# A change to a kernel

A Trainium2 kernel in Tile. Each change is traced through the code before it is run; then its result is given, and at the end why.

## The inputs

From the reference program:

~~~python
D_MODEL = 1024
BATCH = 1
SEQ = 2048
DEPTH = 1
DEC_BATCH = 8
DEC_SEQ = 16
PAST_LEN = 1024
CHUNK = 64
D_CONV = D_MODEL // 2
D_ATTN = D_MODEL - D_CONV
N_HEADS = 8
HEAD_DIM = D_ATTN // N_HEADS
CONV_WIDTH = 31
D_FF = -(-8 * D_MODEL // (3 * 256)) * 256
IN_COLS = 2 * D_CONV + 3 * D_ATTN + N_HEADS
Q_BLOCK = 128
EPS = 1e-6
NEG_INF = -1e30
kernel_name = 'hybrid_conformer_conv_fox_adaln_step'
_drawn_inputs = setup_inputs
def setup_inputs(seed: int = 0) -> dict:
    key = jax.random.key(seed)
    ks = jax.random.split(key, 24)
    def nrm(k, shape, scale):
        return jax.random.normal(k, shape, jnp.float32) * scale
    L = DEPTH
    return {
        'x_prompt': nrm(ks[0], (BATCH, SEQ, D_MODEL), 1.0),
        'x_sample': nrm(ks[1], (DEC_BATCH, DEC_SEQ, D_MODEL), 1.0),
        'cache_k': nrm(ks[2], (L, DEC_BATCH, PAST_LEN, N_HEADS, HEAD_DIM), 1.0),
        'cache_v': nrm(ks[3], (L, DEC_BATCH, PAST_LEN, N_HEADS, HEAD_DIM), 1.0),
        'cache_logf': jax.nn.log_sigmoid(2.0 + nrm(ks[4], (L, DEC_BATCH, PAST_LEN, N_HEADS), 1.0)),
        'state_conv': nrm(ks[5], (L, DEC_BATCH, CONV_WIDTH - 1, D_CONV), 0.5),
        'c_prompt': nrm(ks[6], (BATCH, D_MODEL), 1.0),
        'c_sample': nrm(ks[7], (DEC_BATCH, D_MODEL), 1.0),
        'w_ada': nrm(ks[8], (L, D_MODEL, 6 * D_MODEL), D_MODEL ** -0.5),
        'b_ada': nrm(ks[9], (L, 6 * D_MODEL), 0.02),
        'norm1_g': 1.0 + nrm(ks[10], (L, D_MODEL), 0.02),
        'w_in': nrm(ks[11], (L, D_MODEL, IN_COLS), D_MODEL ** -0.5),
        'b_f': 2.0 + nrm(ks[12], (L, N_HEADS), 0.5),
        'q_norm_g': 1.0 + nrm(ks[13], (L, N_HEADS, HEAD_DIM), 0.02),
        'k_norm_g': 1.0 + nrm(ks[14], (L, N_HEADS, HEAD_DIM), 0.02),
        'conv_w': nrm(ks[15], (L, CONV_WIDTH, D_CONV), CONV_WIDTH ** -0.5),
        'conv_b': nrm(ks[16], (L, D_CONV), 0.02),
        'conv_ln_g': 1.0 + nrm(ks[17], (L, D_CONV), 0.02),
        'conv_ln_b': nrm(ks[18], (L, D_CONV), 0.02),
        'w_out': nrm(ks[19], (L, D_MODEL, D_MODEL), D_MODEL ** -0.5),
        'norm2_g': 1.0 + nrm(ks[20], (L, D_MODEL), 0.02),
        'w_gate': nrm(ks[21], (L, D_MODEL, D_FF), D_MODEL ** -0.5),
        'w_up': nrm(ks[22], (L, D_MODEL, D_FF), D_MODEL ** -0.5),
        'w_down': nrm(ks[23], (L, D_FF, D_MODEL), D_FF ** -0.5),
    }
def setup_inputs(seed=0):
    import zlib
    import numpy as np
    out = dict(_drawn_inputs(seed))
    spreads = {}
    factors = {'norm1_g': 2.95,
     'q_norm_g': 8.0,
     'k_norm_g': 3.02,
     'conv_b': 6.087,
     'conv_ln_g': 8.0,
     'conv_ln_b': 8.0,
     'norm2_g': 4.48,
     'cache_logf': 2.792}
    for name, (base, spread) in spreads.items():
        noise = np.random.default_rng([zlib.crc32(name.encode()), seed]).standard_normal(out[name].shape)
        drawn = base * np.exp(spread * noise) if base else spread * noise
        out[name] = __import__('jax').numpy.asarray(drawn.astype(out[name].dtype))
    for name, factor in factors.items():
        out[name] = (out[name] * factor).astype(out[name].dtype)
    return out
~~~

## The kernel

This version passes the check below. Parts that the changes do not touch are left out, as marked.

~~~python
from contextlib import ExitStack, contextmanager
import concourse.bass as bass
import concourse.tile as tile
from concourse import mybir
F32 = mybir.dt.float32
F32R = mybir.dt.float32r
BF16 = mybir.dt.bfloat16
I32 = mybir.dt.int32
AF = mybir.ActivationFunctionType
ALU = mybir.AluOpType
AX = mybir.AxisListType
PSUM = bass.MemoryType.PSUM
DRAM = bass.MemoryType.DRAM
P = 128
D = 1024
CB = D // P
T = 2048
NTP = T // P
# ... lines 19 to 21 left out
QS = 16
# ... lines 23 to 25 left out
PAST = 1024
# ... lines 27 to 31 left out
EPS = 1e-6
NEG = -1e30
NB = 384
BLOCKS1 = [(b, min(b + NB, TT)) for b in range(0, TT, NB)]
CHUNKS = [(0, 384), (384, 768), (768, 1152), (1152, 1536), (1536, 1920), (1920, 2048), (2048, 2176)]
HALVES = [(0, 368), (368, 736), (736, 1096), (1096, 1456), (1456, 1816), (1816, 2176)]
NW = 368
PAIRS = [(HALVES[i][0], HALVES[i][1] - HALVES[i][0]) for i in (0, 2, 4)]
# ... lines 40 to 62 left out
def weave(*items):
    live = [[g, max(1, n), 0] for g, n in items]
    while live:
        it = min(live, key=lambda x: (x[2] + 0.5) / x[1])
        try:
            next(it[0])
# ... lines 69 to 71 left out
def drain(gen):
    for _ in gen:
        pass
def newton_rsqrt(nc, y, t, v, steps, pin=lambda ins: None):
    for _ in range(steps):
        pin(nc.vector.scalar_tensor_tensor(t, y, -0.5, y, ALU.mult, ALU.mult))
        pin(nc.vector.tensor_tensor(t, t, v, ALU.mult))
        pin(nc.vector.scalar_tensor_tensor(y, t, 1.5, y, ALU.add, ALU.mult))
def rsqrt(nc, pool, v, tag):
# ... lines 81 to 83 left out
    nc.vector.tensor_scalar(y.bitcast(I32), v.bitcast(I32), 1, None, ALU.arith_shift_right)
    nc.vector.tensor_scalar(y.bitcast(I32), y.bitcast(I32), -1, 0x5F3759DF, ALU.mult, ALU.add)
    newton_rsqrt(nc, y, t, v, 3)
    return y
def sample_view(ap):
    return ap.rearrange("p (s q) -> p s q", s=NS)
def per_stream(ap):
    return ap.unsqueeze(2).broadcast_to([P, NS, QS])
class Layer:
    def __init__(self, tc, a):
        self.tc, self.nc, self.a = tc, tc.nc, a
    def pool(self, name, bufs, **kw):
        return self.tc.tile_pool(name=name, bufs=bufs, reuse_waits="tile", **kw)
    def bank(self, tag, name, shape=(P, 512)):
        return self.ps.tile(list(shape), F32, tag=tag, name=name, bufs=BANKS[tag])
    def wide(self, name, dt=F32R, shape=(P, D)):
        return self.big.tile(list(shape), dt, tag="W", name=name)
    def pin(self, ins):
        if self.pinned is not None:
            self.after(ins, self.pinned)
        self.pinned = ins
    def tables(self, name, last):
        self.after(self.nc.scalar.preload_act_table_set(name), last)
    def after(self, ins, last):
        self.tc.add_manual_dep(
            ins.ins, last.ins.name,
            mybir.DependencyInfo(mybir.DependencyClass.NoSync, mybir.DependencyReason.DATA), reason="order")
    def run(self, stop=99):
        tc = self.tc
        self.pinned = None
        self.LZ = ExitStack()
        with ExitStack() as ctx:
            d = self.dram = ctx.enter_context(tc.tile_pool(name="dram", bufs=1, space=DRAM))
            self.keep = ctx.enter_context(self.pool(name="keep", bufs=1))
            self.LB = ExitStack()
            self.big = self.LB.enter_context(self.pool(name="big", bufs=16, side="right"))
            self.ps = ctx.enter_context(self.pool(name="ps", bufs=1, space=PSUM))
            self.h_d = d.tile([P, CB, TT], F32, name="h_d")
            self.u_d = d.tile([P, 4, HIST + T], F32, name="u_d")
            self.y_d = d.tile([P, 4, TT], F32, name="y_d")
            self.q_d = d.tile([H, P, T], F32, name="q_d")
            self.k_d = d.tile([H, P + 2, T], F32, name="k_d")
# ... lines 126 to 131 stand in the diff
            self.bias_d = d.tile([NS * H, QS, PAST + QS], F32, name="bias_d")
            self.qs_d = d.tile([P, NP, P], F32, name="qs_d")
            self.open_input()
            self.load_constants()
            with ExitStack() as c1:
                self.project_u_v(c1)
            if stop > 1:
                self.project_q_k()
            if stop > 2:
                with ExitStack() as c2:
                    self.attention(c2)
                self.out_projection(stop)
                return
            else:
                while self.todo:
                    self.parts(9, TT)
                self.conv_part(999, TT)
            for st in (self.LZ, self.LC, self.RS, self.R, self.L, self.LB):
                st.close()
    def load_constants(self, later=False):
        nc, c, a = self.nc, self.cst, self.a
        def load(name, shape, pool=c):
            t = pool.tile(shape, F32, name=name)
            (nc.sync if later else nc.gpsimd).dma_start(t, a[name])
            return t
        if later:
            self.n2T = load("n2T", [P, CB])
            self.tri = load("tri", [P, P])
            self.cpar = load("cpar", [P, 4, CW + 3], self.keep)
            self.gain = load("gain", [P, 2, NP])
            self.hsum = load("hsum", [P, 2, 32])
            self.himask = load("himask", [P, 1])
            nc.gpsimd.tensor_scalar(self.gain[:, 0, :], self.gain[:, 0, :], HD ** -0.5, 0.0, ALU.mult, ALU.add)
            return
        self.ident = load("ident", [P, P])
        self.sum32 = load("sum32", [P, 32])
        self.bT = load("bT", [P, 48])
        self.n1T = load("n1T", [P, CB])
        self.mod = [self.keep.tile([P, CB, 9], F32, name=f"mod{i}") for i in range(6)]
        self.logf = c.tile([P, NT, H], F32, name="logf")
        self.off = c.tile([P, 5, H], F32, name="off")
        self.ones = c.tile([P, P], F32, name="ones")
        nc.vector.memset(self.ones, 1.0)
        self.mean = c.tile([P, P], F32, name="mean")
        nc.vector.memset(self.mean, 1.0 / (32 * DC))
    def silu_c(self, sp):
        nc = self.nc
        cT = sp.tile([P, CB, 9], F32, name="cT", bufs=1)
        nc.sync.dma_start(cT, self.a["cT"])
        self.sT = self.cst.tile([P, CB, 32], F32, name="sT")
        nc.vector.memset(self.sT, 0.0)
        sg = sp.tile([P, CB, 9], F32, name="sgc", bufs=1)
        nc.scalar.activation(sg, cT, AF.Sigmoid)
        nc.vector.tensor_tensor(self.sT[:, :, 0:9], cT, sg, ALU.mult)
    def ada_load(self, i, c, ws):
        for v, w in zip(i, ws):
            self.nc.sync.dma_start(w, self.a["w_ada"][v * CB + c].rearrange("p k m -> p (k m)"))
        return ws
    def ada(self, i, c, ws, sp, pm):
        nc, a = self.nc, self.a
        for n in range(len(i)):
            for k in range(CB):
# ... lines 194 to 198 left out
        nc.scalar.copy(m[:, :w], pm[:, :w])
        for n, v in enumerate(i):
            o = pm[:, 256 + 32 * n:256 + 32 * n + 9]
            nc.tensor.matmul(o, m[:, n * P:(n + 1) * P], self.sum32[:, 0:9], start=True, stop=True)
            b = self.bT[:, v * CB + c:v * CB + c + 1]
            dst = self.mod[v][:, c, :]
# ... lines 205 to 207 left out
    def open_input(self):
        self.L, self.R, self.LC, self.RS = (ExitStack() for _ in range(4))
# ... lines 210 to 212 left out
        self.hp = self.R.enter_context(self.pool(name="hp", bufs=16, side="right"))
        self.stage = self.RS.enter_context(self.pool(name="stage", bufs=3, side="right"))
# ... lines 215 to 224 left out
    def project_u_v(self, ctx):
        tc, nc, a = self.tc, self.nc, self.a
        hp, stage, lp = self.hp, self.stage, self.lp
        sp = ctx.enter_context(self.pool(name="sp", bufs=2))
        self.silu_c(sp)
        Wu = [None] * CB
        Wv = [None] * CB
        def mm_u(pz, j, c, h, n):
            hi, lo = Wu[c]
            m = slice(j * P, (j + 1) * P)
            for k, (w, x) in enumerate(((hi, h[0]), (lo, h[0]), (hi, h[1]))):
                nc.tensor.matmul(pz[:, :n], w[:, m], x[:, :n], start=(c == 0 and k == 0), stop=(c == CB - 1 and k == 2))
        def gate(pa, pg, j, b0, b1):
            n, npr = b1 - b0, min(b1, T) - b0
# ... lines 239 to 241 left out
            self.pin(nc.vector.tensor_tensor(u[:, :npr], pa[:, :npr], sg[:, :npr], ALU.mult))
            nc.sync.dma_start(self.u_d[:, j, HIST + b0:HIST + b0 + npr], u[:, :npr])
            if npr < n:
                self.pin(nc.vector.tensor_tensor(self.uS[:, j, :, HIST:], sample_view(pa[:, npr:n]), sample_view(sg[:, npr:n]), ALU.mult))
        def project_v(b0, b1, hs, done):
            for i, t in enumerate(range(b0 // P, b1 // P)):
                m = slice(i * P, (i + 1) * P)
                for half, (c0, c1) in enumerate(((0, 260), (260, 520))):
                    pv = self.bank("u", "pvv")
                    for c in range(CB):
                        hi, lo = Wv[c]
                        for k, (x, w) in enumerate(((hs[c][0], hi), (hs[c][0], lo), (hs[c][1], hi))):
                            nc.tensor.matmul(pv[:, :260], x[:, m], w[:, c0:c1], start=(c == 0 and k == 0), stop=(c == CB - 1 and k == 2))
# ... lines 255 to 257 left out
                    nc.scalar.copy(v[:, :e - c0], pv[:, :e - c0])
# ... lines 259 to 261 left out
                if t == NTP:
                    self.todo.append(self.log_forget(NTP, NT, lp))
                elif t % 4 == 3:
                    self.todo.append(self.log_forget(t - 3, t + 1, lp))
# ... lines 266 to 271 left out
        next(hs0)
# ... lines 273 to 276 left out
        next(hs0)
        for c in range(CB):
            if c + 2 < CB:
                ws.append(load(c + 2))
            hs.append(next(hs0))
            Wu[c] = self.split(None, 0, D, c, "wu", nc.vector)
            if c + 1 < CB:
# ... lines 284 to 296 left out
        Wv = [self.split(wvp, 2 * D, 520, c, "wv", nc.vector) for c in range(CB)]
        pending = None
        hs_next = list(self.h_block(*BLOCKS1[1], stage, sp, hp))[2:]
        for bi, (b0, b1) in enumerate(BLOCKS1):
            n = b1 - b0
            for j in range(4) if bi else (3,):
                if bi and j == 1 and bi + 1 < len(BLOCKS1):
                    hs_next = list(self.h_block(*BLOCKS1[bi + 1], stage, sp, hp))[2:]
                pg, pa = self.bank("u", "pg"), self.bank("u", "pa")
                for z, jj in ((pg, j + 4), (pa, j)):
                    for c in range(CB):
                        mm_u(z, jj, c, hs[c], n)
                    self.parts(7, b0)
                gate(pa, pg, j, b0, b1)
            if b1 == TT:
                self.Wqk = []
                for j in range(CB):
# ... lines 314 to 318 left out
                    self.Wqk.append((hi, lo))
                self.conv_state(stage)
                self.tables("natural_log_exp_and_others", self.gated)
            if bi == len(BLOCKS1) - 2:
                pending = (b0, b1, hs)
            else:
                if pending:
                    project_v(*pending, b1)
                project_v(b0, b1, hs, b1)
            hs = hs_next
    def conv_state(self, xp):
# ... lines 330 to 337 left out
        nc.sync.dma_start(a["o_conv_p"], self.u_d[:, :, T:])
    def h_block(self, b0, b1, xp, sp, hp, ep=None):
        nc, a = self.nc, self.a
        n, m = b1 - b0, (b1 - b0) // P
        npr = min(b1, T) - b0
        ss = sp.tile([P, 4], F32, tag="ss", name="ss")
        for i in range(m):
            x = xp.tile([P, D], F32, tag="st", name="x") if xp else self.wide("x", F32)
            nc.sync.dma_start(x, a["x"][b0 + i * P:b0 + (i + 1) * P, :])
# ... lines 347 to 350 left out
        nc.gpsimd.tensor_scalar(v, v, 1.0 / D, EPS, ALU.mult, ALU.add)
        self.pin(nc.vector.tensor_scalar(r.bitcast(I32), v.bitcast(I32), 1, None, ALU.arith_shift_right))
        self.pin(nc.vector.tensor_scalar(r.bitcast(I32), r.bitcast(I32), -1, 0x5F3759DF, ALU.mult, ALU.add))
# ... lines 354 to 358 left out
        pr = self.bank("tr", "pr")
        for i in range(m):
            dg = sp.tile([P, P], F32, tag="dg", name="dg")
            nc.gpsimd.tensor_scalar(dg, self.ident, r[:, i:i + 1], 0.0, ALU.mult, ALU.add)
            nc.tensor.matmul(pr[:, i * P:(i + 1) * P], self.ones, dg, start=True, stop=True)
        R = sp.tile([P, NB], F32, tag="R", name="R")
        nc.scalar.copy(R[:, :n], pr[:, :n])
        yield
        for c in range(CB):
# ... lines 368 to 370 left out
            nc.sync.dma_start(h[:, :n], a["xT"][:, c, b0:b1])
            nc.gpsimd.tensor_tensor(h[:, :n], h[:, :n], R[:, :n], ALU.mult)
            sh, sc = self.mod[0][:, c, :], self.mod[1][:, c, :]
            nc.scalar.activation(h[:, :npr], h[:, :npr], AF.Identity, bias=sh[:, 0:1], scale=sc[:, 0:1])
            if npr < n:
                hv = sample_view(h[:, npr:n])
                nc.vector.tensor_tensor(hv, hv, per_stream(sc[:, 1:9]), ALU.mult)
                nc.vector.tensor_tensor(hv, hv, per_stream(sh[:, 1:9]), ALU.add)
            nc.sync.dma_start(self.h_d[:, c, b0:b1], h[:, :n])
# ... lines 380 to 382 left out
    def project_q_k(self):
        tc, nc, a = self.tc, self.nc, self.a
        hp = self.hp
        W = self.Wqk
# ... lines 387 to 391 left out
        nc.scalar.copy(self.hsel, raw[:, 0:2])
        self.masks = self.cst.tile([P, 3, P], BF16, name="masks")
        nc.scalar.copy(self.masks[:, 0:2], raw[:, 2:4])
        nc.scalar.copy(self.masks[:, 2], self.ident)
        self.RS.close()
        zp = self.LZ.enter_context(self.pool(name="zq", bufs=2))
        def load(b0, b1):
            n = b1 - b0
            hs = []
            for c in range(CB):
# ... lines 402 to 404 left out
                nc.sync.dma_start(h[:, :n], self.h_d[:, c, b0:b1])
                nc.scalar.activation(hh[:, :n], h[:, :n], AF.Copy)
                nc.gpsimd.tensor_tensor(hl[:, :n], h[:, :n], f32(hh[:, :n]), ALU.subtract)
                hs.append((hh, hl))
            return hs
        def product(j, hs, n):
            z = self.bank("u", "z")
            hi, lo = W[j]
            for c in range(CB):
                m = slice(c * P, (c + 1) * P)
                hh, hl = hs[c]
                for k, (w, x) in enumerate(((hi, hh), (lo, hh), (hi, hl))):
                    nc.tensor.matmul(z[:, :n], w[:, m], x[:, :n], start=(c == 0 and k == 0), stop=(c == CB - 1 and k == 2))
            zs = zp.tile([P, NB], F32, tag="z", name="zs", bufs=13)
            nc.scalar.copy(zs[:, :n], z[:, :n])
# ... lines 420 to 426 left out
        def finish(b0, b1, zs, ss, sqs, tag):
            n = b1 - b0
            sums(ss, 1, sqs, n)
            v = zp.tile([P, NB], F32, tag="v", name="rv", bufs=1)[:, :n]
            self.pin(nc.vector.tensor_scalar(v, ss[:, :n], 1.0 / HD, EPS, ALU.mult, ALU.add))
            y = zp.tile([P, NB], F32, tag="y", name="ry", bufs=1)[:, :n]
            nc.scalar.activation(y, v, AF.Ln)
            nc.scalar.activation(y, y, AF.Exp, scale=-0.5)
            yield
            newton_rsqrt(nc, y, zp.tile([P, NB], F32, tag="t", name="rt", bufs=1)[:, :n], v, 2, self.pin)
# ... lines 437 to 442 left out
            for g in range(NP):
                for w in range(2):
                    if w == 0 or 2 * n > 512:
                        bank, at = self.bank(tag, "R"), 0
                    R = bank[:, at:at + n]
                    at += n
                    nc.tensor.matmul(R, self.hsel[32 * g:32 * g + 32, w, :], X[32 * g:32 * g + 32, :n], start=True, stop=True,
                                     tile_position=(32 * g, 0))
                    y = zp.tile([P, NB], F32, tag="qn", name="qn")
                    if b0 < LATE:
                        nc.scalar.activation(y[:, :n], R, AF.Copy, scale=self.gain[:, w, g:g + 1])
                        nc.gpsimd.tensor_tensor(y[:, :n], zs[w][g][:, :n], y[:, :n], ALU.mult)
                    else:
                        nc.vector.scalar_tensor_tensor(y[:, :n], zs[w][g][:, :n], self.gain[:, w, g:g + 1], R, ALU.mult, ALU.mult)
# ... lines 457 to 460 left out
                    e = min(b1, T)
                    for h in range(2):
                        nc.sync.dma_start((self.q_d, self.k_d)[w][2 * g + h, 0:P, b0:e].rearrange("(l r) t -> r l t", l=2),
                                          f32(parts[HD * h:HD * h + HD, :, :e - b0]))
                    if w:
                        nc.sync.dma_start(a["o_k"][g, :, b0:b1], y[:, :n])
                    elif b1 > T:
                        nc.sync.dma_start(self.qs_d[:, g, :], y[:, T - b0:n])
                    yield
        hs_next = load(*BLOCKS1[0])
        for bi, (b0, b1) in enumerate(BLOCKS1):
            n = b1 - b0
# ... lines 473 to 477 left out
            for w in range(2):
                for g in range(NP):
                    if w == 0 and g == 2 and bi + 1 < len(BLOCKS1):
                        hs_next = load(*BLOCKS1[bi + 1])
                    z, sq = product(w * NP + g, hs, n)
                    zs[w].append(z)
                    sqs[w].append(sq)
# ... lines 485 to 488 left out
                    if b1 == TT and w * NP + g > 1:
                        for _ in range(4):
                            next(self.ahead, 0)
            self.todo.append(finish(b0, b1, zs, ss, sqs[1], "ss" if b1 == TT else "tr"))
    def log_forget(self, t0, t1, sp):
# ... lines 494 to 520 left out
        nc.tensor.matmul(pc[:, 1].rearrange("p t h -> p (t h)"), self.ones, x, start=True, stop=True)
        yield
        sums = sp.tile([P, 2, 4, H], F32, tag="lfs", name="lfs", bufs=1)
        nc.scalar.copy(sums, pc[:, 0:2])
        off = self.off
        for i in range(4):
            if t0 + i == 0:
                gp.memset(off[:, 0, :], 0.0)
            elif i == 0:
# ... lines 530 to 541 left out
        nc.tensor.transpose(pt[:64, :], parts.rearrange("p w t h -> p (w t h)"), self.ident)
        ct = sp.tile([64, P], F32, tag="lft", name="lft", bufs=1)
        nc.scalar.copy(ct, pt[:64, :])
# ... lines 545 to 548 left out
    def parts(self, taps, done):
        self.conv_part(taps, done)
        for g in self.todo[:]:
            if next(g, 1):
                self.todo.remove(g)
    def conv_part(self, taps, done):
        self.credit = min(self.credit, 1) + taps
        while self.credit > 0:
# ... lines 557 to 563 left out
            if next(self.conv, 1):
                self.conv = None
    def conv_taps(self, ch):
# ... lines 567 to 569 left out
        prompt = c0 < T
        for jp in range(2):
# ... lines 572 to 576 left out
            def shaped(ap):
                return ap[:, :n] if prompt else sample_view(ap[:, :n])
# ... lines 579 to 583 left out
            for k in range(CW):
                for i in range(2):
# ... lines 586 to 589 left out
                    if k == 0:
                        nc.scalar.activation(dst, src, AF.Identity, bias=self.cpar[:, j, CW:CW + 1], scale=w)
# ... lines 592 to 596 left out
    def conv_norm(self, ch, sp, bank):
# ... lines 598 to 602 left out
        def channel_mean(src):
            pm = bank
            for j in range(4):
                nc.tensor.matmul(pm[32 * j:32 * j + 32, :n], self.ones[:, 0:32], src[j], start=True, stop=True,
                                 tile_position=(0, 32 * j))
            m = sp.tile([P, 512], F32, tag="cm", name="cm")
            nc.scalar.copy(m[:, :n], pm[:, :n])
            po = bank
            nc.tensor.matmul(po[:, :n], self.mean, m[:, :n], start=True, stop=True)
# ... lines 612 to 614 left out
        nc.scalar.copy(ms[:, :n], mu[:, :n])
        yield
        sqs = []
        for j in range(4):
# ... lines 619 to 621 left out
            sqs.append(sq[:, :n])
# ... lines 623 to 625 left out
        nc.vector.tensor_scalar(v, var[:, :n], EPS, None, ALU.add)
        r = sp.tile([P, 512], F32, tag="cr", name="cr")[:, :n]
        nc.scalar.activation(r, v, AF.Ln)
        nc.scalar.activation(r, r, AF.Exp, scale=-0.5)
        newton_rsqrt(nc, r, sp.tile([P, 512], F32, tag="cm", name="ct")[:, :n], v, 2)
# ... lines 631 to 636 left out
    def operands(self):
# ... lines 638 to 646 left out
        def operand(name, k=None):
            t = self.wide(name, shape=(P, 2, 512))
            if k:
                nc.scalar.copy(t[HD:P].rearrange("r h (x c) -> r (h x) c", c=P), aux[k][HD:P].unsqueeze(1).broadcast_to([HD, 8, P]))
# ... lines 651 to 657 left out
        yield from self.take(self.maxima_of_all, AHEAD)
    def attention(self, ctx):
        nc, a = self.nc, self.a
        drain(self.ahead)
        self.R.close()
        self.akp = ctx.enter_context(self.pool(name="akp", bufs=6, side="right"))
        wk = self.awk = ctx.enter_context(self.pool(name="awk", bufs=2, side="right"))
# ... lines 665 to 668 left out
        drain(self.load(0))
        for n, (p, qb) in enumerate(STEPS):
            parts = [(self.attend(p, qb, n), 8 * (qb + 1))]
            if n + 1 < len(STEPS):
                parts.append((self.load(n + 1), 4))
            if n == 0:
                parts.append((self.last_parts(), 12))
            units += 8 * (qb + 1)
            k = units + LEAD - scored
            parts.append((self.take(self.maxima_of_all, k, MAXIMA_BY), k))
            scored += k
            if n >= FIRST:
                k = int(nback * (units - quiet) / (total - quiet) / BACK) + 1 - done
                parts.append((self.take(back, k, BACK_BY), k))
# ... lines 683 to 686 left out
        drain(back)
    def take(self, gen, k, by=0):
        for _ in range(k):
            with later(self.tc, by):
                end = next(gen, 1)
# ... lines 692 to 694 left out
    def last_parts(self):
        while self.todo:
            self.parts(0, TT)
            yield
    def background(self):
# ... lines 700 to 702 left out
        def lanes(items):
            items, live = list(items), [None, None]
            while items or any(live):
                for i in range(2):
                    if live[i] is None and items:
                        live[i] = items.pop(0)(banks[i])
                    if live[i] is not None:
                        try:
                            next(live[i])
# ... lines 712 to 714 left out
        with self.pool(name="cn", bufs=2) as cn:
# ... lines 716 to 718 left out
            while self.conv_done < TT:
                self.conv_part(2, TT)
                yield
            yield from lanes((lambda bank, ch=ch: self.conv_norm(ch, cn, bank)) for ch in (3, 4))
        self.LC.close()
        with self.pool(name="smp", bufs=1) as sm, self.pool(name="smc", bufs=2) as self.smc:
# ... lines 725 to 727 left out
            yield from lanes((lambda bank, b=b: self.sample_batch(b, bank)) for b in range(NS))
            for g in range(NP):
                nc.sync.dma_start(self.cat_d[:, 4 + g, T:], self.catS[:, g].rearrange("p s q -> p (s q)"))
    def keys(self, p):
        nc = self.nc
        K1, K2s = [], []
        for kb in range(4):
# ... lines 735 to 740 left out
            K1.append(k1)
            K2s.append(K2)
            yield K1, K2s
    def load(self, n):
# ... lines 745 to 753 left out
        self.V.setdefault(p, []).append(v)
    def score_maxima(self):
        nc = self.nc
        spread = None
        for n, (p, qb) in enumerate(STEPS):
            if qb == 0:
                self.loading = self.keys(p)
            self.kv[p] = next(self.loading)
# ... lines 762 to 783 left out
    def spread_maxima(self, Z, Q2):
        nc, r = self.nc, slice(AUX, AUX + 8)
        pz = self.bank("tr", "pz", (P, P))
        nc.tensor.transpose(pz, Z, self.ident)
# ... lines 788 to 791 left out
    def attend(self, p, qb, n):
# ... lines 793 to 807 left out
        for kt in range(nkt):
# ... lines 809 to 811 left out
            for h in range(2):
# ... lines 813 to 820 left out
                waiting.append((kt, h, off, e))
# ... lines 822 to 828 left out
        nc.scalar.copy(pvs, pv)
        sm = self.bank("tr", "sm")
        for h in range(2):
            if qb:
                nc.vector.tensor_tensor(sums[h, 0], sums[h, 0], sums[h, 1], ALU.add)
            nc.tensor.matmul(sm[HD * h:HD * h + HD, :], self.ones[:, 0:HD], sums[h, 0], start=True, stop=True, tile_position=(0, HD * h))
        r = wk.tile([P, 512], F32, tag="rs", name="rs", bufs=1)
        nc.scalar.activation(r, sm, AF.Ln)
        self.last_exp = nc.scalar.activation(r, r, AF.Exp, scale=-1.0)
# ... lines 838 to 842 left out
    def sample_setup(self, bank):
        nc, a, sm = self.nc, self.a, self.smp
        self.Qbd = sm.tile([P, NP, NS, 2, QS], F32, name="Qbd")
        bias = sm.tile([P, PAST + QS], F32, tag="S", name="bias", bufs=2)
# ... lines 847 to 861 left out
        for kt in range(8):
            nc.tensor.matmul(pt[:n, 2 * kt:2 * kt + 2], lf[:, kt, :], self.ones[:, 0:2], start=True, stop=True)
# ... lines 864 to 867 left out
        for b in range(2):
# ... lines 869 to 871 left out
            nc.vector.tensor_tensor(
                bias[:n, b * 512:(b + 1) * 512].rearrange("p (i k) -> p i k", i=4), pb[:n],
# ... lines 874 to 881 left out
        nc.vector.tensor_scalar(bias[:n, PAST:], pn[:n, :], -1.0, None, ALU.mult)
        nc.sync.dma_start(self.bias_d, bias[:n].unsqueeze(1).broadcast_to([n, QS, PAST + QS]))
    def sample_batch(self, b, bank):
        nc, a, sm = self.nc, self.a, self.smp
        S = sm.tile([P, PAST + QS], F32, tag="S", name="S", bufs=2)
        nc.sync.dma_start(S, self.bias_d[b * H:(b + 1) * H].rearrange("h q k -> (h q) k"))
        kS = sm.tile([P, NP, QS], F32, tag="kS", name="kS", bufs=2)
        nc.sync.dma_start(kS, a["o_k"][:, :, T + b * QS:T + (b + 1) * QS].rearrange("g p t -> p g t"))
        vs = []
        for c in range(3):
            c0, w = c * 512, (512, 512, QS)[c]
            if c < 2:
# ... lines 894 to 897 left out
                vs.append(v)
# ... lines 899 to 911 left out
        nc.scalar.activation(S, S, AF.Exp, bias=nm, accum_out=rs)
# ... lines 913 to 915 left out
        for c in range(2):
            pp = bank.rearrange("p (i k) -> p i k", i=4)
            for i in range(4):
                nc.tensor.transpose(pp[:, i, :], S[:, (4 * c + i) * P:(4 * c + i + 1) * P], self.ident)
            pT = sm.tile([P, 4, P], F32, tag="pT", name="pT", bufs=3)
            nc.scalar.copy(pT, pp)
            pts.append(pT)
            yield
        pp = bank[:, :P]
        nc.tensor.transpose(pp[:QS, :], S[:, PAST:], self.ident)
        pn = sm.tile([P, P], F32, tag="pTn", name="pTn", bufs=2)
        nc.scalar.copy(pn[:QS, :], pp[:QS, :])
        vn = sm.tile([QS, DC], F32, tag="vn", name="vn")
        nc.sync.dma_start(vn, a["o_v"][T + b * QS:T + (b + 1) * QS, :])
# ... lines 930 to 943 left out
        nc.tensor.transpose(po.rearrange("p g h q -> p (g h q)"), ob, self.ident)
# ... lines 945 to 948 left out
        for i in ((2, 3), (4, 5)):
            w = self.smc.tile([P, 2, CB * P], F32, tag="kc", name="wada2")
# ... lines 951 to 960 left out
            with ExitStack() as c1:
                self.ffn_up(c1)
            with ExitStack() as c1:
                self.ffn_down(c1)
    def accumulators(self):
        return [self.bank(t, "acc") for t in ("u", "u", "u", "cv", "cv", "tr", "tr", "ss")]
    def accumulate(self, acc, terms, n, first, last):
        for j, z in enumerate(acc):
            m = slice(j * P, (j + 1) * P)
            for i, (hi, lo, yh, yl) in enumerate(terms):
                for k, (w, y) in enumerate(((hi, yh), (lo, yh), (hi, yl))):
                    self.nc.tensor.matmul(z[:, :n], w[:, m], y, start=(first and i == 0 and k == 0),
                                          stop=(last and i == len(terms) - 1 and k == 2))
    def scaled_add(self, z, v, j, x, b0, b1):
        nc = self.nc
        n, npr = b1 - b0, min(b1, T) - b0
        m = self.mod[v][:, j, :]
        nc.vector.scalar_tensor_tensor(x[:, :npr], z[:, :npr], m[:, 0:1], x[:, :npr], ALU.mult, ALU.add)
        if npr < n:
            zv, xv = sample_view(z[:, npr:n]), sample_view(x[:, npr:n])
            nc.vector.tensor_tensor(zv, zv, per_stream(m[:, 1:9]), ALU.mult)
            nc.vector.tensor_tensor(xv, xv, zv, ALU.add)
    def parts_of(self, hi, lo, raw, engine):
        self.nc.scalar.activation(hi, raw, AF.Copy)
        engine.tensor_tensor(lo, raw, f32(hi), ALU.subtract)
    def split_rows(self, hi, lo, src, ring, tag):
        for i in range(2):
            t = slice(512 * i, 512 * i + 512)
            raw = ring.tile([P, 512], F32, tag=tag, name="raw")
            self.nc.sync.dma_start(raw, src[:, t])
            self.parts_of(hi[:, t], lo[:, t], raw, self.nc.vector)
    def project_out(self, ctx):
# ... lines 993 to 1034 stand in the diff
            tail = []
            for i, c in enumerate(order):
                if c not in W:
                    W[c] = self.wide("woh"), self.wide("wol")
                    self.split_rows(*W[c], a["w_out"][c * P:(c + 1) * P, :], cp, "w")
                raw = cp.tile([P, NW], F32, tag="cr", name="cr")[:, :n]
                hl = cp.tile([P, NW], F32R, tag="cl", name="cl")[:, :n]
                hh = cp.tile([P, NW], F32R, tag="ch", name="ch")[:, :n]
                nc.sync.dma_start(raw, self.cat_d[:, c, b0:b1])
                if c < 4:
                    nc.scalar.activation(raw, raw, AF.Silu, bias=self.cpar[:, c, CW + 2:CW + 3], scale=self.cpar[:, c, CW + 1:CW + 2])
                self.parts_of(hh, hl, raw, nc.gpsimd)
                tail.append((*W[c], hh, hl))
                if b1 < TT or i < CB - 2:
                    self.accumulate(acc, tail, n, i == 0, i == CB - 1)
                    tail = []
            if b1 == TT:
                self.pump()
            self.accumulate(acc, tail, n, False, True)
# ... lines 1054 to 1060 stand in the diff
                xs.append(x)
                if j == 0:
                    nc.scalar.activation(ssum[:, :n], x[:, :n], AF.Square)
                else:
                    sq = sp.tile([P, NW], F32, tag="sq", name="sqo", bufs=2)
# ... lines 1066 to 1074 stand in the diff
            if x is not None:
                nc.vector.tensor_tensor(t[:, :n], x[:, :n], y[:, :n], ALU.subtract)
            nc.sync.dma_start(dst[:, q, k, :n], t[:, :n])
    def rings(self, ctx):
        self.ring = {k: [] for k in "TWR"}
        self.count = dict.fromkeys("TWR", 0)
        for k, n in (("T", 8), ("W", 4), ("R", 4)):
            self.slots(ctx, k, n)
        self.tr = ctx.enter_context(self.pool(name="traw", bufs=6))
        self.W, self.T = [], []
        self.next_w, self.next_t = self.weights(), self.rights()
# ... lines 1086 to 1092 stand in the diff
        self.ring[kind] += [(pool, f"{kind}{len(self.ring[kind]) + i}") for i in range(n)]
    def slot(self, kind):
        pool, tag = self.ring[kind][self.count[kind] % len(self.ring[kind])]
        self.count[kind] += 1
        shape, dt = {"T": ([P, 2, NW], F32R), "W": ([P, 2, 512], F32R), "R": ([P, 512], F32)}[kind]
        return pool.tile(shape, dt, tag=tag, name="r" + kind)
    def pump(self):
        for k, made, gen in (("W", self.W, self.next_w), ("T", self.T, self.next_t)):
            while len(made) < self.used[k] + len(self.ring[k]) and next(gen, None):
                pass
    def rights(self):
        for src, n in ((self.ht_d, 4), (self.gt_d, NF // 2)):
            for p, (_, w) in enumerate(PAIRS):
                for q in range(7):
                    for k in range(n):
                        raw = self.tr.tile([P, NW], F32, tag="raw", name="traw")[:, :w]
                        self.nc.sync.dma_start(raw, src[:, p, q, k, :w])
                        t = self.slot("T")
                        self.parts_of(t[:, 0, :w], t[:, 1, :w], raw, self.nc.vector)
                        self.T.append(t)
                        yield 1
    def load_w(self, src):
        t = self.slot("R")[:, :src.shape[-1]]
        self.nc.sync.dma_start(t, src)
        return t
    def sums(self, S, src, A, q):
        nc = self.nc
        def get(i):
            if i not in A:
                A[i] = self.load_w(src[i])
            return A[i]
        def put(q, x, y, op):
            t = self.slot("R")[:, :src[0].shape[-1]]
            nc.vector.tensor_tensor(t, x, y, op)
            nc.sync.dma_start(S[SUMS[q]], t)
            A["S", q] = t
        if q in PLAIN:
            return get(PLAIN[q])
        if q == 2:
            put(3, get(2), get(3), ALU.add)
            put(2, A["S", 3], get(0), ALU.subtract)
        elif q == 4:
            put(4, get(0), get(2), ALU.subtract)
        elif q == 5:
            put(5, get(1), A["S", 2], ALU.subtract)
        return A["S", q]
    def up_quarters(self, f):
        return ([self.a[nm][f][:, 4 * h:4 * h + 4].rearrange("p c m -> p (c m)") for nm in ("w_gate", "w_up") for h in range(2)],
                [self.sup_d[f, i] for i in range(4)])
# ... lines 1142 to 1145 left out
    def weights(self):
        def split(raw):
            t = self.slot("W")
            w = raw.shape[-1]
            self.parts_of(t[:, 0, :w], t[:, 1, :w], raw, self.nc.vector)
            self.W.append(t)
        def kept(A, S, q):
            return self.load_w(A[PLAIN[q]] if q in PLAIN else S[SUMS[q]])
        for p in range(len(PAIRS)):
# ... lines 1155 to 1158 left out
                        split(kept(A, S, q) if p else self.sums(S, A, held, q))
                        yield 1
        for p in range(len(PAIRS)):
            for q in range(7):
                for j in range(4):
                    for c in range(len(KC)):
                        split(kept(*self.down_quarters(j, c), q))
                        yield 1
    def down_sums(self):
        for c in range(len(KC)):
            for j in range(4):
                A, S = self.down_quarters(j, c)
                held = {}
                for q in SUMS:
                    if q != 3:
                        self.sums(S, A, held, q)
                yield
    def product(self, p, n, at, evac, last):
        nc = self.nc
        w = PAIRS[p][1]
        z = self.bank(BANK8[self.nbank % 8], "z")[:, :w]
        self.nbank += 1
        for k in range(n):
            W = self.W[self.used["W"] + k // 4]
            m = slice(k % 4 * P, k % 4 * P + P)
            t = self.T[at + k]
            for i, (x, y) in enumerate(((0, 0), (1, 0), (0, 1))):
                nc.tensor.matmul(z, W[:, x, m], t[:, y, :w], start=(k == 0 and i == 0), stop=(k == n - 1 and i == 2))
        self.used["W"] += -(-n // 4)
        if last:
            self.used["T"] += n
        evac(z)
        self.pump()
# ... lines 1192 to 1198 stand in the diff
            add = nc.vector.tensor_tensor
            if q == 0:
                e["U"] = tile("U", w, 4)
                nc.scalar.copy(e["U"], z)
            elif q == 1:
                e["1"] = tile("1", w, 4)
                add(e["1"], z, e["U"], ALU.add)
                nc.scalar.activation(e["1"], e["1"], AF.Silu)
            elif q == 2:
                add(e["U"], z, e["U"], ALU.add)
            elif q == 3:
                e["X"] = tile("X", w, 3)
                nc.scalar.copy(e["X"], z)
            elif q == 4:
                e["V"] = tile("V", w, 3)
                add(e["V"], z, e["U"], ALU.add)
                add(e["U"], e["U"], e["X"], ALU.add)
                add(e["X"], e["X"], e["V"], ALU.add)
            elif q == 5:
                add(e["U"], z, e["U"], ALU.add)
                nc.scalar.activation(e["U"], e["U"], AF.Silu)
                add(e["U"], e["U"], e["X"], ALU.mult)
            else:
                add(e["V"], z, e["V"], ALU.add)
                add(e["1"], e["1"], e["V"], ALU.mult)
        self.pump()
        at = 0
        for p, (_, w) in enumerate(PAIRS):
            for f in range(0, NF, 2):
                E = [{}, {}]
# ... lines 1229 to 1234 stand in the diff
                if p and f % 4 == 0:
                    next(later_sums, None)
            at += 28
        drain(later_sums)
        self.at = at
    def ffn_down(self, ctx):
        nc, a = self.nc, self.a
        sp = ctx.enter_context(self.pool(name="dsp", bufs=4))
        add = nc.vector.tensor_tensor
        def tile(k, w, bufs=4):
            return sp.tile([P, NW], F32, tag="d" + k, name="d" + k, bufs=bufs)[:, :w]
        def out(p, m, half, z):
            b, w = PAIRS[p]
            b += half * w
            x = tile("x", w, 6)
            nc.sync.dma_start(x, self.x1_d[:, m, b:b + w])
            self.scaled_add(z, 5, m, x, b, b + w)
            nc.sync.dma_start(a["y"][:, m, b:b + w], x)
        def evac(e, p, j, q, z, w):
            if q == 0:
                e["U"] = tile("U", w)
                nc.scalar.copy(e["U"], z)
            elif q == 1:
                t = tile("t", w, 3)
                add(t, z, e["U"], ALU.add)
                out(p, j, 0, t)
            elif q == 2:
                add(e["U"], z, e["U"], ALU.add)
            elif q == 3:
                e["X"] = tile("X", w)
                nc.scalar.copy(e["X"], z)
            elif q == 4:
# ... lines 1267 to 1271 left out
            elif q == 5:
# ... lines 1273 to 1278 left out
        for p, (_, w) in enumerate(PAIRS):
# ... lines 1280 to 1285 left out
_OUTS = {
    "y": (P, CB, TT), "o_k": (NP, P, TT), "o_v": (TT, DC), "o_f": (P, NT, H),
    "o_conv_p": (P, 4, HIST), "o_conv_s": (P, 4 * NS * HIST),
}
def host_layout(inp):
# ... lines 1291 to 1294 left out
    x = np.concatenate([inp["x_prompt"].reshape(T, D), inp["x_sample"].reshape(P, D)], 0)
    chan = np.concatenate([inp["conv_w"][0], inp["conv_b"], inp["conv_ln_g"], inp["conv_ln_b"]], 0)
    cc = np.concatenate([inp["c_prompt"], inp["c_sample"]], 0)
    def cols(w):
        return c(w.reshape(CB, P, -1, P).transpose(2, 1, 0, 3))
    r = {
        "x": x,
        "xT": c(x.reshape(TT, CB, P).transpose(2, 1, 0)),
        "cT": c(cc.reshape(9, CB, P).transpose(2, 1, 0)),
        "w_ada": cols(inp["w_ada"][0]),
        "bT": c(inp["b_ada"].reshape(48, P).T),
        "n1T": c(inp["norm1_g"].reshape(CB, P).T),
        "n2T": c(inp["norm2_g"].reshape(CB, P).T),
# ... lines 1308 to 1310 left out
        "gain": c(np.stack([inp["q_norm_g"].reshape(NP, P).T, inp["k_norm_g"].reshape(NP, P).T], 1)),
# ... lines 1312 to 1316 left out
        "w_down": c(inp["w_down"][0].reshape(NF // 2, 2, P, CB, P).transpose(1, 3, 2, 0, 4)),
# ... lines 1318 to 1320 left out
        "ident": np.eye(P, dtype=np.float32),
# ... lines 1322 to 1333 left out
    r["himask"] = (i % 8 == 0).astype(np.float32)[:, None].copy()
# ... lines 1335 to 1344 left out
def host_outputs(r):
# ... lines 1346 to 1352 left out
    out = (y[:T].reshape(1, T, D), y[T:].reshape(NS, QS, D),
           k[:T].reshape(1, 1, T, H, HD), v[:T].reshape(1, 1, T, H, HD), f[:T].reshape(1, 1, T, H), cp,
           k[T:].reshape(1, NS, QS, H, HD), v[T:].reshape(1, NS, QS, H, HD), f[T:].reshape(1, NS, QS, H), cs)
    return tuple(np.ascontiguousarray(o) for o in out)
def kernel(**inputs):
    import concourse.bacc as _bacc
    from concourse.bass_utils import run_bass_kernel_spmd as _run
# ... lines 1360 to 1368 left out
~~~

## The check

Each version is built for the chip and then run in the instruction-level simulator with its race detector on. The run must end, and the outputs must be finite and agree with the reference within bounds. A version can fail by a data race, a semaphore race, a deadlock, NaN or inf, wrong values, a read of memory that it has not written, or a refusal by the build. The simulator fills memory that was never written with NaN and refuses most reads of bytes that still belong to an earlier tile. Tile gives a tile its slot at its first write; tiles of one tag take their slots in the order in which the code first writes them, while other ready work may be reordered; a deadlock over slots is found when the kernel is built.

## Change 1, to the kernel above

~~~diff
--- before.py
+++ after.py
@@ -126,6 +126,7 @@
             self.cat_d = d.tile([P, CB, TT], F32, name="cat_d")
             self.x1_d = d.tile([P, CB, TT], F32, name="x1_d")
             self.ht_d = d.tile([P, 3, 7, 4, NW], F32, name="ht_d")
+            self.r_d = d.tile([len(HALVES), P, NW], F32, name="r_d")
             self.gt_d = d.tile([P, 3, 7, NF // 2, NW], F32, name="gt_d")
             self.sup_d = d.tile([NF, 4, P, 512], F32, name="sup_d")
             self.sdn_d = d.tile([3, 4, 4, P, 512], F32, name="sdn_d")
@@ -993,42 +994,36 @@
         nc, a = self.nc, self.a
         cp = ctx.enter_context(self.pool(name="ocp", bufs=3))
         sp = ctx.enter_context(self.pool(name="osp", bufs=1))
-        mean = sp.tile([P, P], F32, name="mean2")
+        ones = sp.tile([P, P], F32, name="ones2")
+        nc.vector.memset(ones, 1.0)
+        mean = sp.tile([P, 2], F32, name="mean2")
         nc.vector.memset(mean, 1.0 / D)
+        ident = sp.tile([P, P], F32, name="ident2")
+        nc.sync.dma_start(ident, a["ident"])
         self.tables("silu_and_others", self.last_exp)
         order = (4, 5, 6, 7, 0, 1, 2, 3)
         W = {}
-        halves = {}
-        def norm(bi, xs, ssum):
-            b0, b1 = HALVES[bi]
-            p = bi // 2
-            n, npr = b1 - b0, min(b1, T) - b0
+        def root(bi, ssum):
+            n = HALVES[bi][1] - HALVES[bi][0]
+            m = n // 4
             pr = self.bank("ss", "pr")
-            nc.tensor.matmul(pr[:, :n], mean, ssum[:, :n], start=True, stop=True)
-            v, R, t = (sp.tile([P, NW], F32, tag=k, name="o" + k)[:, :n] for k in "vRt")
-            nc.vector.tensor_scalar(v, pr[:, :n], EPS, None, ALU.add)
-            nc.vector.tensor_scalar(R.bitcast(I32), v.bitcast(I32), 1, None, ALU.arith_shift_right)
-            nc.vector.tensor_scalar(R.bitcast(I32), R.bitcast(I32), -1, 0x5F3759DF, ALU.mult, ALU.add)
-            newton_rsqrt(nc, R, t, v, 3)
-            for i in range(CB):
-                j = i // 2 + 4 * (i % 2)
-                x = xs[j]
-                nc.gpsimd.tensor_tensor(x[:, :n], x[:, :n], R, ALU.mult)
-                sh, sc = self.mod[3][:, j, :], self.mod[4][:, j, :]
-                nc.scalar.activation(x[:, :npr], x[:, :npr], AF.Identity, bias=sh[:, 0:1], scale=sc[:, 0:1])
-                if npr < n:
-                    hv = sample_view(x[:, npr:n])
-                    nc.vector.tensor_tensor(hv, hv, per_stream(sc[:, 1:9]), ALU.mult)
-                    nc.vector.tensor_tensor(hv, hv, per_stream(sh[:, 1:9]), ALU.add)
-                if bi % 2 == 0:
-                    nc.sync.dma_start(self.ht_d[:, p, j // 4, j % 4, :n], x[:, :n])
-                elif j >= 4:
-                    k = j - 4
-                    xo = halves[bi - 1]
-                    t2 = sp.tile([P, NW], F32, tag="t2", name="ot2", bufs=2)
-                    self.right_sides(self.ht_d[:, p], k, n, xo[k], xo[j], xs[k], x, xo[k], t2, xo[j])
-            halves[bi] = xs
-        pending = None
+            for i in range(4):
+                nc.tensor.matmul(pr[:m, 2 * i:2 * i + 2], ssum[:, i * m:(i + 1) * m], mean, start=True, stop=True)
+            v, r, t = (sp.tile([P, 4], F32, tag=k, name="o" + k)[:m] for k in "vrt")
+            nc.vector.tensor_scalar(v, pr[:m, 0:8:2], EPS, None, ALU.add)
+            nc.vector.tensor_scalar(r.bitcast(I32), v.bitcast(I32), 1, None, ALU.arith_shift_right)
+            nc.vector.tensor_scalar(r.bitcast(I32), r.bitcast(I32), -1, 0x5F3759DF, ALU.mult, ALU.add)
+            newton_rsqrt(nc, r, t, v, 3)
+            for i in range(4):
+                dg = sp.tile([P, NW // 4], F32, tag="dg", name="odg", bufs=4)[:m, :m]
+                nc.vector.tensor_scalar(dg, ident[:m, :m], r[:, i:i + 1], None, ALU.mult)
+                nc.tensor.matmul(pr[:, i * m:(i + 1) * m], ones[:m], dg, start=True, stop=True)
+            R = sp.tile([P, NW], F32, tag="R", name="oR", bufs=2)
+            nc.scalar.copy(R[:, :n], pr[:, :n])
+            if bi < 2:
+                return R
+            nc.sync.dma_start(self.r_d[bi, :, :n], R[:, :n])
+        pending, first = None, []
         for bi, (b0, b1) in enumerate(HALVES):
             n = b1 - b0
             acc = self.accumulators()
@@ -1054,7 +1049,7 @@
             xs = []
             ssum = sp.tile([P, NW], F32, tag="ssum", name="ssum", bufs=2)
             for j in range(CB):
-                x = sp.tile([P, NW], F32, tag="x", name="xo", bufs=24)
+                x = sp.tile([P, NW], F32, tag="x", name="xo", bufs=20)
                 nc.sync.dma_start(x[:, :n], a["xT"][:, j, b0:b1])
                 self.scaled_add(acc[j], 2, j, x, b0, b1)
                 nc.sync.dma_start(self.x1_d[:, j, b0:b1], x[:, :n])
@@ -1066,9 +1061,52 @@
                     nc.scalar.activation(sq[:, :n], x[:, :n], AF.Square)
                     nc.gpsimd.tensor_tensor(ssum[:, :n], ssum[:, :n], sq[:, :n], ALU.add)
             if pending:
-                norm(*pending)
-            pending = (bi, xs, ssum)
-        norm(*pending)
+                R = root(*pending)
+                if bi < 3:
+                    first.append(R)
+                if bi == 2:
+                    drain(self.norm(0, sp, lambda k, h: xs01[h][k], first))
+            if bi < 2:
+                xs01 = (xs01 if bi else []) + [xs]
+            pending = (bi, ssum)
+        root(*pending)
+    def norm(self, p, pool, x1, R):
+        nc = self.nc
+        b, n = PAIRS[p]
+        for k in range(CB // 2):
+            xs = []
+            for h, j in ((0, k), (0, 4 + k), (1, k), (1, 4 + k)):
+                b0 = b + h * n
+                npr = min(b0 + n, T) - b0
+                x = x1(j, h)
+                nc.gpsimd.tensor_tensor(x[:, :n], x[:, :n], R[h][:, :n], ALU.mult)
+                sh, sc = self.mod[3][:, j, :], self.mod[4][:, j, :]
+                nc.scalar.activation(x[:, :npr], x[:, :npr], AF.Identity, bias=sh[:, 0:1], scale=sc[:, 0:1])
+                if npr < n:
+                    hv = sample_view(x[:, npr:n])
+                    nc.vector.tensor_tensor(hv, hv, per_stream(sc[:, 1:9]), ALU.mult)
+                    nc.vector.tensor_tensor(hv, hv, per_stream(sh[:, 1:9]), ALU.add)
+                if h == 0:
+                    nc.sync.dma_start(self.ht_d[:, p, j // 4, k, :n], x[:, :n])
+                xs.append(x)
+                yield
+            t2 = pool.tile([P, NW], F32, tag="t2", name="ot2", bufs=1)
+            self.right_sides(self.ht_d[:, p], k, n, *xs, xs[0], t2, xs[1])
+            yield
+    def norms(self, pool):
+        nc = self.nc
+        for p in range(1, len(PAIRS)):
+            b, n = PAIRS[p]
+            R = []
+            for h in range(2):
+                r = pool.tile([P, NW], F32, tag="nR", name="nR", bufs=2)
+                nc.sync.dma_start(r[:, :n], self.r_d[2 * p + h, :, :n])
+                R.append(r)
+            def x1(j, h):
+                x = pool.tile([P, NW], F32, tag="nx", name="nx", bufs=4)
+                nc.sync.dma_start(x[:, :n], self.x1_d[:, j, b + h * n:b + h * n + n])
+                return x
+            yield from self.norm(p, pool, x1, R)
     def right_sides(self, dst, k, n, b11, b21, b12, b22, t1, t2, t4):
         nc = self.nc
         for q, t, x, y in ((3, t1, b12, b11), (5, b22, None, None), (4, b12, b22, b12), (2, t2, b22, t1), (6, t4, b21, t2)):
@@ -1086,7 +1124,7 @@
         self.used = {"W": 0, "T": 0}
         self.nbank = 0
     def grow(self, ctx):
-        for k, n, side in (("W", 6, "right"), ("T", 13, "right"), ("T", 9, None), ("R", 12, None)):
+        for k, n, side in (("R", 11, None), ("W", 6, "right"), ("T", 13, "right"), ("T", 9, None)):
             self.slots(ctx, k, n, side)
     def slots(self, ctx, kind, n, side=None):
         pool = ctx.enter_context(self.pool(name=f"{kind}{len(self.ring[kind])}", bufs=1, **({"side": side} if side else {})))
@@ -1192,7 +1230,7 @@
     def ffn_up(self, ctx):
         nc = self.nc
         sp = ctx.enter_context(self.pool(name="fsp", bufs=4))
-        later_sums = self.down_sums()
+        later_sums, norms = self.down_sums(), self.norms(sp)
         def tile(k, w, bufs):
             return sp.tile([P, NW], F32, tag="e" + k, name="e" + k, bufs=bufs)[:, :w]
         def evac(e, q, z, w):
@@ -1229,6 +1267,8 @@
                 for q in range(7):
                     for u in range(2):
                         self.product(p, 4, at + 4 * q, lambda z: evac(E[u], q, z, w), f == NF - 2 and u == 1)
+                        if p == 0 and f and u == 0:
+                            next(norms, None)
                         if q == 6:
                             nc.sync.dma_start(self.gt_d[:, p, u, f // 2, :w], E[u]["1"])
                 self.right_sides(self.gt_d[:, p], f // 2, w, E[0]["1"], E[1]["1"], E[0]["U"], E[1]["U"], *(tile("t", w, 6) for _ in range(3)))
~~~

### Trace

1. Hunks in order.
   - `run`: new DRAM tile `r_d` [6, 128, 368].
   - `project_out`: `mean2` shrinks to [P,2]. `ones2` and `ident2` are added. `norm` is replaced by `root` (bank "ss", tags v, r, t, dg, R).
   - x ring: `bufs=24` becomes `bufs=20`.
   - Loop tail: `root` runs per half, `norm(0)` is drained at bi 2, and later roots go to `r_d`.
   - New methods `norm` and `norms` use tags t2, nR and nx. They read `x1_d` and `r_d` and write `ht_d`.
   - `grow`: R drops from 12 to 11 and moves first.
   - `ffn_up`: creates `norms(sp)` and steps it inside the p == 0 loop.

2. Shapes in `root`. Widths are 368, 368, 360, 360, 360, 360, so m is 92 or 90 and 4m = n exactly. `ssum[:, i*m:(i+1)*m]` stationary (128 x m) with `mean` [128,2] gives `pr[:m, 2i:2i+2]`. `pr[:m, 0:8:2]` is [m,4], which matches v. `ones[:m]` (K = m, 128 columns) with `dg` [m,m] gives [128,m], so the last slice ends at n. PSUM is read by vector and scalar only. These are legal operands.

3. Do the repeated `start=True` matmuls in one bank destroy data? The Trainium skill's PSUM page says that such a matmul clears bits over the bank and quadrants, not data. Nothing accumulates here, so columns 0:8 stay readable. The v read precedes the diagonal matmuls through the chain v, r, dg for the same tile, and it is a tracked overlap besides. Closed.

4. Who writes ident2, ones2 and mean2? One DMA and two memsets, all traced before the loop. Closed.

5. Do 20 x slots lock up? Halves 0 and 1 hold tiles 0..15 until `norm(0)`, traced at bi 2 after that half's eight x writes. Tiles 16..19 take the other four slots. Tile 20 (bi 2, j 4) cannot take tile 0's slot: tile 0 is needed by `right_sides` beside tiles multiplied by root(1)'s R. That root uses bank "ss" after `acc[7]`, whose evacuation writes tile 23. A fixed rotation would therefore be circular. However, slots come from a free pool, and tile 16 has no accessor after its scaled_add, `x1_d` store and square, because only `if bi < 2` keeps xs. Tile 20 takes tile 16's slot, and tile 23 takes tile 19's. The count 16 + 4 = 20 suffices, so no cycle follows.

6. Bank "ss": root(bi-1) is traced after `acc[7]` of bi is evacuated and before the next accumulators. The order is acc, pr, acc, with releases in between. Closed.

7. R values. At bi 1, root(0) is appended. At bi 2, root(1) is appended and `first` has two entries. R has `bufs=2`, and root(2)'s R follows `norm(0)`'s last use in the code. r_d[2..5] are written by roots 2..5, and `norms` reads 2p+h = 2, 3, 4, 5. The last root comes after the loop, before the FFN. Every name has its writer.

8. Arguments of `right_sides`. The old call passed xo[k], xo[4+k], xs[k], x and temporaries xo[k], t2, xo[4+k]. The new xs is (h0,k), (h0,4+k), (h1,k), (h1,4+k), with xs[0], t2, xs[1]. These are the same operands. The quarter index j // 4 and k agree with the old j % 4. For p = 2, h = 1: b0 = 1816, npr = 232 and 128 sample columns remain, as before.

9. Is `ht_d` for p = 1 and p = 2 written before `rights` reads it? The writes are now traced only by `next(norms, None)` under `if p == 0 and f and u == 0`, so the first one is at f = 2. The reader is `self.nc.sync.dma_start(raw, src[:, p, q, k, :w])` inside `rights`, driven by `pump`: `while len(made) < self.used[k] + len(self.ring[k])`.

10. Ring T has 8 entries from `rings`, plus 13 and 9 from `grow`, making 30. One p needs 7 * 4 = 28 right sides. The call to `grow` sits in left-out lines. Could it come later than the first products? `used["T"]` rises only with `last`, that is f == NF - 2 and u == 1. With 8 entries only T[0..7] would exist, and the product at q = 2 of f = 0 indexes T[8]. So the ring must already have grown to hold at least 28 by then, and both added T blocks come in the one `grow` loop.

11. Count with used T = 0 and ring 30. `pump` makes T[0] to T[29]. T[27] is p 0, q 6, k 3. T[28] is p 1, q 0, k 0 and T[29] is p 1, q 0, k 1. Both are made at the `self.pump()` before the loop, or at latest by a product's pump in f = 0. Each product ends with `self.pump()`, and nothing in it tests whether `norms` has progressed.

12. At that point, who has written `ht_d[:, 1, 0, 0, :360]`? `norm(0)` writes p = 0 only. The old code wrote bi 2 through bi 5 into `ht_d` within `project_out`, and that block is gone. The new writer's first step for p = 1 comes at f = 2, after T[28] has been traced. Tile's access history gives the read no producer. The later write instead becomes a write after read that waits for this DMA, so reordering cannot put the data in first. T[28] and T[29] take never-written DRAM, and `parts_of` splits them.

13. Middle and last trips. NF = 2816 / 128 = 22, so f = 2..20 gives 10 * 7 = 70 steps, against 2 * 4 * 5 = 40 yields. `norms` is complete by f = 12, and T[30] onward is made only in f = 20, after all writes. So only the two look-ahead tiles are hit, on every schedule. The two are used at p = 1, q = 0 for every f.

14. Space: fsp gains 7 slots of 1472 bytes (2 nR, 4 nx, 1 t2), and R gives back one 2048-byte slot. Pool totals are partly left out, so no total can be formed.

15. Weighing: the shapes, the slot count and the bank order close. The certain fault is the 30-deep right-side ring loading two tiles of pair 1 from `ht_d` before any instruction writes them. The forecast is a read of never-written memory, which would appear as NaN further on. A space refusal is only possible.

Verdict before the run: it reads memory that it has not written, or goes out of bounds (chance of passing: 5 in 100).

### Result

The version produced NaN or inf.

~~~text
NonfiniteError: ht_d_73 has 46080 nan elements, 100%
~~~

## Trying a fix

Steps 9 to 12 found this fault. The message's `ht_d_73` is the DRAM tile `ht_d`, and 46080 = 128 * 360 is one whole right side of pair 1. A repair must hold `rights` back until `norm(p)` has been traced.

~~~diff
--- before.py
+++ after.py
@@ -128,4 +128,5 @@
             self.ht_d = d.tile([P, 3, 7, 4, NW], F32, name="ht_d")
             self.r_d = d.tile([len(HALVES), P, NW], F32, name="r_d")
+            self.normed = 0
             self.gt_d = d.tile([P, 3, 7, NF // 2, NW], F32, name="gt_d")
             self.sup_d = d.tile([NF, 4, P, 512], F32, name="sup_d")
@@ -1094,4 +1095,5 @@
             self.right_sides(self.ht_d[:, p], k, n, *xs, xs[0], t2, xs[1])
             yield
+        self.normed = p + 1
     def norms(self, pool):
         nc = self.nc
@@ -1142,4 +1144,6 @@
         for src, n in ((self.ht_d, 4), (self.gt_d, NF // 2)):
             for p, (_, w) in enumerate(PAIRS):
+                while p and src is self.ht_d and self.normed <= p:
+                    yield 0
                 for q in range(7):
                     for k in range(n):
~~~

`yield 0` ends the loop in `pump` without making a tile, so pair 1 is read only after its writes are traced. `normed` reaches 2 at step 21 of `norms` and 3 at step 41, out of 70 steps in the p == 0 loop, so T[28] and T[56] exist before use. No tile or byte is added, and the failing version had already been built. What remains is a later fault that the NaN hid. Chance of passing: 89 in 100.

The patched version passed the check.

The pass confirms that the patched version ends with values within bounds and that no fault of the R ring was hidden by the NaN; it was not run on a chip. The patch cures the fault: `yield 0` only postpones tracing T[28] and T[29], so only part of that early prefetch is given up. "A repair must hold `rights` back" is too strong: stepping `norms` through pair 1 before the pump that makes T[28] would also mend it.

## Why change 1 failed

The deciding rule is Tile's, not a line of this kernel: Tile derives a dependency from accesses traced earlier, so a read traced first waits for no later write.

Before the change, `norm` wrote all pairs of `ht_d` inside `project_out`, so the look-ahead of ring T met only data with a traced producer.

A chip would be harmed too (not run). The DMA would fetch whatever DRAM holds, and every pair 1 product at q = 0 would use it.

The trace in hindsight. The cause was reached; steps 9 to 12 decided it, and their counts hold.

Step 15 is false in one phrase: the read "would appear as NaN further on". The message names `ht_d` itself, so the check fired on the tensor being read.

Step 10 rested on the left-out call of `grow`, but drew its timing from the need for the first pair's right sides. Step 14 left space open. The failing run reached simulation, so the build found room and no slot deadlock, which also settles step 5. The trace named space as a second possible fault, and the patched version does not have it.

To carry over. When a producer is moved from an earlier phase into a lazily stepped generator, compare how far the consumer's prefetch ring runs ahead (here 30 entries against 28 per pair) with the first call that traces the writes.
